# A change to a kernel

A Trainium2 kernel in Tile for eight cores. Each change is traced through the code before it is run; then its result is given, and at the end why.

## The inputs

From the reference program:

~~~python
D_MODEL = 1024
BATCH = 1
SEQ = 512
DEPTH = 1
HEAD_DIM = 64
N_BRANCHES = 4
BRANCH_WIDTH = 256
RWKV_HEADS = 4
RWKV_WIDTH = RWKV_HEADS * HEAD_DIM
RWKV_DECAY_RANK = 64
RWKV_ICL_RANK = 64
RWKV_GATE_RANK = 128
RWKV_DECAY_SCALE = 0.606531
RWKV_LN_EPS = 64e-5
RWKV_COLS = 3 * RWKV_WIDTH + RWKV_DECAY_RANK + RWKV_ICL_RANK + RWKV_GATE_RANK
DIL_PATTERNS = ((128, 1), (512, 4), (2048, 16))
DIL_GROUPS = 3
DIL_HEADS_PER_GROUP = 4
DIL_HEADS = DIL_GROUPS * DIL_HEADS_PER_GROUP
DIL_QKV = DIL_HEADS * HEAD_DIM
DIL_COLS = 3 * DIL_QKV
DIFF_HEADS = 4
DIFF_QK_DIM = 32
DIFF_V_DIM = 2 * DIFF_QK_DIM
DIFF_Q_COLS = DIFF_HEADS * 2 * DIFF_QK_DIM
DIFF_V_COLS = DIFF_HEADS * DIFF_V_DIM
DIFF_COLS = 2 * DIFF_Q_COLS + DIFF_V_COLS
DIFF_QBLOCK = 128
DIFF_SUBLN_EPS = 1e-5
CONV_CHANNELS = 256
CONV_WIDTH = 31
CONV_COLS = 2 * CONV_CHANNELS
CONV_LN_EPS = 1e-5
GATE_COLS = N_BRANCHES * D_MODEL
IN_COLS = RWKV_COLS + DIL_COLS + DIFF_COLS + CONV_COLS + GATE_COLS
~~~

## The kernel

This version passes the check below. Parts that the changes do not touch are left out, as marked.

~~~python
import numpy as np
import ml_dtypes
import concourse.bass as bass
from concourse import mybir
BF = mybir.dt.bfloat16
F32 = mybir.dt.float32
AF = mybir.ActivationFunctionType
OP = mybir.AluOpType
AX = mybir.AxisListType
GRP = [list(range(8))]
HD = ("core_a", "core_b")
A8 = ("core_a", "core_b", "hbm")
BIG = 1.0e30
DECAY = -0.606531 * 0.5
def input_shard_spec():
    return {
        "rwkv_w0": (None, HD),
        "rwkv_a0": (None, HD),
        "rwkv_k_k": (None, HD),
        "rwkv_k_a": (None, HD),
        "rwkv_ln_g": (None, HD),
        "rwkv_ln_b": (None, HD),
# ... lines 23 to 43 left out
    blk2 = np.zeros((128, 2), np.float32)
# ... lines 45 to 76 left out
def kernel(tc, ins, outs):
    nc = tc.nc
    V, S, T, G, Y = nc.vector, nc.scalar, nc.tensor, nc.gpsimd, nc.sync
# ... lines 80 to 89 left out
    wp = es.enter_context(tc.sbuf_pool(name="wp", bufs=1))
    sb = es.enter_context(tc.sbuf_pool(name="sb", bufs=2))
    s1 = es.enter_context(tc.sbuf_pool(name="s1", bufs=1))
    pp = es.enter_context(tc.psum_pool(name="pp", bufs=1))
    def pa(shape, dt=F32, tag="pa", bufs=2):
        return pp.tile(shape, dt, name=tag, tag=tag, bufs=bufs)
    PBC = (("pb", 2), ("pb", 2), ("pc", 1), ("pb", 2))
    x = ins["x"][0]
    xt = s1.tile([128, 4, 1024], BF, name="xt", tag="xt")
    gpre = cp.tile([128, 1024], BF, name="gpre")
    mats = cp.tile([128, 11, 128], BF, name="mats")
    ident = mats[:, 0, :]
    w_in = ins["w_in"][0].rearrange("(k p) n -> p k n", p=128)
    def ldx(e, t):
        e.dma_start(out=xt[:, t], in_=x[t * 128:(t + 1) * 128, :])
# ... lines 105 to 109 left out
    S.dma_start(out=mats[:, 0:1, :], in_=cb_d[:, 0:1, :])
    blk2 = cp.tile([128, 2], BF, name="blk2")
    wup = wp.tile([128, 64], BF, name="wup")
    pr = cp.tile([8, 64], BF, name="pr")
    pz = cp.tile([2, 128], BF, name="pz")
    pgb = cp.tile([4, 128], BF, name="pgb")
    for q, nm in enumerate(["rwkv_w0", "rwkv_a0", "rwkv_k_k", "rwkv_k_a"]):
        G.dma_start(out=pr[3 + q:4 + q, :], in_=ins[nm][:, :])
    G.dma_start(out=pr[7:8, :], in_=ins["rwkv_r_k"][0])
    G.dma_start(out=pz[0:2, :], in_=ins["rwkv_mu"][0, 768:1024].rearrange("(i c) -> i c", c=128))
# ... lines 120 to 125 left out
    wz = wp.tile([128, 8, 256], BF, name="wz")
    Y.dma_start(out=wz[:], in_=w_in[:, :, 768:1024])
    wrkv = wp.tile([128, 8, 3, 64], BF, name="wrkv")
# ... lines 129 to 131 left out
    watt = wp.tile([128, 8, 12, 64], BF, name="watt", tag="watt")
    for i in [1, 2, 4, 5, 0, 3, 9, 10, 7, 8, 6, 11]:
        Y.dma_start(out=watt[:, :, (0, 2, 3, 1)[i] if i < 4 else i], in_=w_in[:, :, bass.ds(64 * hd + 256 * (4 + i), 64)])
    tabs = s1.tile([128, 1792], F32, name="tabs", tag="tabs")
    Y.dma_start(out=tabs[:], in_=tab_d[bass.ds(pid, 1), :, :].rearrange("a p c -> (a p) c"))
    wconv = wp.tile([128, 8, 512], BF, name="wconv", tag="wconv")
    Y.dma_start(out=wconv[:], in_=w_in[:, :, 4096:4608])
    wg = wp.tile([128, 8, 4, 128], BF, name="wg", tag="wg")
    for n in [3, 1, 2, 0]:
        Y.dma_start(out=wg[:, :, n], in_=w_in[:, :, bass.ds(4608 + 1024 * n + 128 * pid, 128)])
    wb = wp.tile([64, 3, 4, 128], BF, name="wb")
    Y.dma_start(out=wb[:], in_=ins["w_branch"][0, 0:3].rearrange("n (h p) c -> p n h c", p=64))
    wbd = wp.tile([128, 2, 128], BF, name="wbd")
    Y.dma_start(out=wbd[:], in_=ins["w_branch"][0, 3].rearrange("(k p) c -> p k c", p=128))
    xo = cp.tile([128, 512], BF, name="xo")
    gn = {}
    for nm in ["norm_mix_post", "norm_ffn_pre", "norm_ffn_post"]:
        gn[nm] = cp.tile([128, 512], BF, name="g_" + nm)
# ... lines 150 to 153 left out
    pair = cp.tile([128, 128], F32, name="pair")
    Y.dma_start(out=pair[:], in_=pair_d[:, :])
    wout = [wp.tile([128, 8, 512], BF, name="wout%d" % u, tag=("wconv", "watt")[u]) for u in range(2)]
    wf = wp.tile([128, 2, 8, 352], BF, name="wf", tag="dgw")
    wd = wp.tile([128, 3, 1024], BF, name="wd")
    Y.dma_start(out=wd[:, 0:2, :], in_=ins["ffn_w_down"][0, 0:256].rearrange("(k p) n -> p k n", p=128))
    Y.dma_start(out=wd[0:96, 2, :], in_=ins["ffn_w_down"][0, 256:352])
    mhalf = cp.tile([128, 8], F32, name="mhalf")
    V.memset(mhalf[:], -0.5)
    ones = cp.tile([128, 128], F32, name="ones")
    V.memset(ones[:], 1.0)
    rpn = []
    def rpow(o, i, eps):
        rpn.append(0)
        e = s1.tile([128, 2], F32, name="rpe%d" % len(rpn))
        e = e[0:i.shape[0], 0:i.shape[1]]
        V.tensor_scalar(e, i, eps, None, OP.add)
        return G.tensor_tensor(o, e, mhalf[0:i.shape[0], 0:i.shape[1]], OP.pow)
    PADL = 128
    hT = s1.tile([128, 8, PADL + 512], BF, name="hT", tag="hT")
    ss = cp.tile([128, 4], F32, name="ss")
    rs = cp.tile([128, 4], F32, name="rs")
    ET = mybir.EngineType
    rsi, xgs, pts = [], [], []
    junkp = pp.tile([128, 512], F32, name="junkp", tag="pg", bufs=2)
    warm = cp.tile([128, 512], BF, name="warm")
    V.memset(warm[:], 0.0)
    V.memset(hT[:, :, 0:PADL], 0.0)
    def sq_(t):
        junk = sb.tile([128, 1024], BF, name="junk", bufs=1)
        S.activation(junk[:], xt[:, t], AF.Square, scale=1.0 / 32, accum_out=ss[:, t:t + 1])
    def rs_(t):
        return rpow(rs[:, t:t + 1], ss[:, t:t + 1], 1e-6).ins
    def xg_(t):
        xg = sb.tile([128, 1024], BF, name="xg")
        V.tensor_tensor(xg[:], xt[:, t], gpre[:], OP.mult)
        xgs.append(xg)
    def xn_(t):
        xn = sb.tile([128, 1024], BF, name="xn")
        r = V.tensor_scalar(xn[:], xgs[t][:], rs[:, t:t + 1], None, OP.mult).ins
        pt = pa([128, 8, 128], BF, *PBC[t])
        for k in range(8):
            lt = T.transpose(pt[:, k, :], xn[:, 128 * k:128 * k + 128], ident)
        pts.append(pt)
        return r, lt.ins
    def ev_(t, eng, lo, hi):
        eng(hT[:, lo:hi, PADL + 128 * t:PADL + 128 * t + 128], pts[t][:, lo:hi, :])
    with tc.manual_schedule(engines={ET.DVE, ET.Activation, ET.PE}):
        def keep(n):
            for _ in range(n):
                T.matmul(junkp[:, 0:256], lhsT=warm[:, 0:128], rhs=warm[:, 0:256], start=True, stop=True)
# ... lines 205 to 227 left out
        G.dma_start(out=pr[0:3, :], in_=ins["rwkv_mu"][0, 0:768].rearrange("(i c) -> i c", c=256)[:, bass.ds(64 * hd, 64)])
    with tc.issue_after(lastrs):
        G.dma_start(out=pgb[:, :], in_=ins["gate_bias"][0].rearrange("(i c) -> i c", c=1024)[:, bass.ds(128 * pid, 128)])
    hw = s1.tile([128, 8, 384], BF, name="hw", tag="hw")
# ... lines 232 to 235 left out
    gup = wp.tile([128, 64], BF, name="gup")
    G.dma_start(out=gup[:], in_=ins["rwkv_g_up"][0])
    ctab = cp.tile([128, 2], F32, name="ctab")
    G.dma_start(out=ctab[:], in_=core_d[bass.ds(pid, 1), :, :].rearrange("a p c -> (a p) c"))
    cw = cp.tile([34, 256], BF, name="cw")
    G.dma_start(out=cw[0:31, :], in_=ins["conv_dw_w"][0, :, 0, :])
    for i, nm in enumerate(["conv_dw_b", "conv_ln_g", "conv_ln_b"]):
        G.dma_start(out=cw[31 + i:32 + i, :], in_=ins[nm][:, :])
    lng = cp.tile([128, 64], BF, name="lng")
    G.dma_start(out=lng[:], in_=ins["rwkv_ln_g"][0].partition_broadcast(128))
    lnb = cp.tile([128, 64], BF, name="lnb")
    G.dma_start(out=lnb[:], in_=ins["rwkv_ln_b"][0].partition_broadcast(128))
# ... lines 248 to 251 left out
    prm = cp.tile([128, 8], F32, name="prm")
# ... lines 253 to 256 left out
    pzm = cp.tile([128, 2], F32, name="pzm")
# ... lines 258 to 260 left out
    omu = cp.tile([128, 3], F32, name="omu")
    V.tensor_scalar(omu[:], prm[:, 0:3], -1.0, 1.0, OP.mult, OP.add)
    omz = cp.tile([128, 2], F32, name="omz")
    V.tensor_scalar(omz[:], pzm[:, 0:2], -1.0, 1.0, OP.mult, OP.add)
    wa0 = cp.tile([128, 2], F32, name="wa0")
    V.tensor_scalar(wa0[:], prm[:, 3:5], 0.5, None, OP.mult)
    kah = cp.tile([128, 2], F32, name="kah")
# ... lines 268 to 270 left out
    HALO = 127
    zz = [None, None]
    def zproj(zi, tag="pa"):
        ps = pp.tile([128, 257], F32, name="zps", tag=tag, bufs={"pa": 2, "pg": 2}[tag])
        for k in range(8):
            zl = T.matmul(ps[:], lhsT=wz[:, k, 128 * zi:128 * zi + 128], rhs=hw[:, k, HALO:HALO + 257], start=k == 0, stop=k == 7).ins
        tm = sb.tile([128, 256], F32, name="ztm")
        S.activation(tm[:], ps[:, 1:257], AF.Identity, scale=omz[:, zi:zi + 1])
        zm = s1.tile([128, 256], BF, name="zm%d" % zi)
        V.scalar_tensor_tensor(zm[:], ps[:, 0:256], pzm[:, zi:zi + 1], tm[:], OP.mult, OP.add)
        zz[zi] = zm
        return zl
    def rkv(i, tag="pa"):
        ps = pp.tile([128, 129], F32, name="rps", tag=tag, bufs={"pa": 2, "pg": 2, "pb": 2}[tag])
        for c in range(2):
            for k in range(8):
                T.matmul(ps[64 * c:64 * c + 64, :], lhsT=wrkv[:, k, i, :], rhs=hw[:, k, HALO + 128 * c:HALO + 128 * c + 129], start=k == 0, stop=k == 7)
        tm = sb.tile([128, 128], F32, name="rtm")
        S.activation(tm[:], ps[:, 1:129], AF.Identity, scale=omu[:, i:i + 1])
        m = s1.tile([128, 128], BF, name="mix%d" % i)
        V.scalar_tensor_tensor(m[:], ps[:, 0:128], prm[:, i:i + 1], tm[:], OP.mult, OP.add)
        return m
# ... lines 293 to 302 left out
    tw = s1.tile([128, 128], F32, name="tw")
    S.activation(tw[:], psw[:], AF.Tanh, scale=0.5, bias=wa0[:, 0:1])
    ta = s1.tile([128, 128], BF, name="ta")
    S.activation(ta[:], psa[:], AF.Tanh, scale=0.5, bias=wa0[:, 1:2])
    sq = s1.tile([128, 128], BF, name="sq")
    S.activation(sq[:], km[:], AF.Square, scale=prm[:, 5:6])
    kkr = s1.tile([128, 128], BF, name="kkr")
    V.tensor_scalar(kkr[:], km[:], prm[:, 5:6], None, OP.mult)
    pss = pp.tile([128, 2], F32, name="pss", tag="pg", bufs=2)
    T.matmul(pss[:], lhsT=sq[:], rhs=blk2[:], start=True, stop=True)
    kss = s1.tile([128, 2], F32, name="kss")
    V.tensor_scalar(kss[:], pss[:], 1e-24, None, OP.max)
    krs = s1.tile([128, 2], F32, name="krs")
    krsi = G.tensor_tensor(krs[:], kss[:], mhalf[:, 0:2], OP.pow).ins
    krb = s1.tile([128, 2, 64], BF, name="krb")
    V.tensor_copy(krb[:], krs[:].unsqueeze(2).to_broadcast([128, 2, 64]))
    psr = pp.tile([128, 128], F32, name="psr", tag="pg", bufs=2)
    T.matmul(psr[:], lhsT=krb[:].rearrange("p a b -> p (a b)"), rhs=ident, start=True, stop=True)
    vm = rkv(2, "pb")
    dgw = wp.tile([128, 2, 31, 128], BF, name="dgw", tag="dgw")
    def diag_taps(m):
        G.affine_select(dgw[:, m], cwT[:, m, :].unsqueeze(2).to_broadcast([128, 31, 128]), [[0, 31], [-1, 128]], OP.is_equal, 0.0, base=0, channel_multiplier=1)
    with tc.issue_after(krsi):
        lamt = cp.tile([128, 4, 32], BF, name="lamt")
        for i, nm in enumerate(["diff_lam_q1", "diff_lam_k1", "diff_lam_q2", "diff_lam_k2"]):
            G.dma_start(out=lamt[:, i, :], in_=ins[nm][0].partition_broadcast(128))
        sublg = cp.tile([128, 64], BF, name="sublg")
        G.dma_start(out=sublg[:], in_=ins["diff_subln_g"][0].partition_broadcast(128))
    cc = s1.tile([128, 129], F32, name="cc")
    V.memset(cc[:, 0:1], 0.0)
    V.tensor_tensor_scan(cc[:, 1:129], ones[:], tw[:], 0.0, OP.add, OP.add)
    winc = s1.tile([128, 128], BF, name="winc")
    wexc = s1.tile([128, 128], BF, name="wexc")
    winv = s1.tile([128, 128], BF, name="winv")
    wend = s1.tile([128, 1], F32, name="wend")
# ... lines 338 to 341 left out
    kkn = s1.tile([128, 128], BF, name="kkn")
    V.tensor_tensor(kkn[:], kkr[:], psr[:], OP.mult)
    an = s1.tile([128, 128], BF, name="an")
    V.tensor_scalar(an[:], ta[:], -0.5, -0.5, OP.mult, OP.add)
    q1 = s1.tile([128, 128], BF, name="q1")
    V.tensor_scalar(q1[:], ta[:], kah[:, 0:1], kah[:, 1:2], OP.mult, OP.add)
    kp = s1.tile([128, 128], BF, name="kp")
    V.tensor_tensor(kp[:], km[:], q1[:], OP.mult)
    bet = s1.tile([128, 128], BF, name="bet")
    V.tensor_tensor(bet[:], kkn[:], an[:], OP.mult)
    ar = s1.tile([128, 2, 128], BF, name="ar")
    V.tensor_tensor(ar[:, 0, :], kkn[:], wexc[:], OP.mult)
    V.tensor_tensor(ar[:, 1, :], rm[:], winc[:], OP.mult)
    bk = s1.tile([128, 2, 128], BF, name="bk")
    V.tensor_tensor(bk[:, 0, :], bet[:], winv[:], OP.mult)
    V.tensor_tensor(bk[:, 1, :], kp[:], winv[:], OP.mult)
    bkh = s1.tile([128, 2, 128], BF, name="bkh")
    V.tensor_scalar(bkh[:], bk[:], wend[:, 0:1], None, OP.mult)
    rk = s1.tile([128, 128], BF, name="rk")
    V.scalar_tensor_tensor(rk[:], rm[:], prm[:, 7:8], kp[:], OP.mult, OP.mult)
    ptt = pp.tile([128, 4, 128], BF, name="ptt", tag="tr", bufs=1)
# ... lines 363 to 366 left out
    tkm = s1.tile([128, 4, 128], BF, name="tkm")
    av = s1.tile([128, 2, 2, 64], BF, name="av")
    S.copy(tkm[:, 1:4, :], ptt[:, 1:4, :])
    S.copy(av[:, :, 0, :], ptt[:, 0, :].rearrange("p (c f) -> p c f", c=2))
    abT, akT, qbT, qkT, X0, lev1 = [], [], [], [], [], []
    TG = ("pa", "pg")
# ... lines 373 to 381 left out
    for c in range(2):
        pm, pm2 = pms[c]
        xm = [s1.tile([128, 128], BF, name="xm%d_%d" % (c, q)) for q in range(2)]
        ml = s1.tile([128, 128], BF, name="ml%d_1" % c)
# ... lines 386 to 390 left out
    mts = [s1.tile([128, 2, 2, 128], BF, name="mt%d" % c) for c in range(2)]
# ... lines 392 to 399 left out
    pcw = pp.tile([128, 2, 34], F32, name="pcw", tag="tr", bufs=1)
    for m in range(2):
        T.matmul(pcw[:, m, :], lhsT=cw[:, 128 * m:128 * m + 128], rhs=ident[0:34, 0:34], start=True, stop=True)
    cwT = s1.tile([128, 2, 31], BF, name="cwT")
    S.activation(cwT[:], pcw[:, :, 0:31], AF.Identity, scale=0.5)
    cpar = cp.tile([128, 2, 3], F32, name="cpar")
    S.copy(cpar[:, :, 0:1], pcw[:, :, 31:32])
    S.activation(cpar[:, :, 1:3], pcw[:, :, 32:34], AF.Identity, scale=0.5)
    lev = [[None, lev1[0]] + [None] * 5, [None, lev1[1]] + [None] * 5]
    for l in range(2, 7):
        for c in range(2):
            ml = s1.tile([128, 128], BF, name="ml%d_%d" % (c, l))
            lastml = G.tensor_tensor(ml[:], abT[c], mats[:, 3 + l, :], OP.mult).ins
            lev[c][l] = ml
    wd1 = s1.tile([64, 1], F32, name="wd1")
    dg = s1.tile([64, 2, 64], F32, name="dg")
    rt1 = s1.tile([64, 128], BF, name="rt1")
    with tc.issue_after(lastml):
        G.tensor_copy(wd1[:], wend[64:128, :])
        G.tensor_scalar(dg[:, 0, :], ident[0:64, 0:64], wend[0:64, 0:1], None, OP.mult)
        G.tensor_scalar(dg[:, 1, :], ident[0:64, 0:64], wd1[:, 0:1], None, OP.mult)
        G.tensor_copy(rt1[:], ar[64:128, 1, :])
        diag_taps(0)
        diag_taps(1)
    pk = pp.tile([128, 2, 64], F32, name="pk", tag="tr", bufs=1)
    for c in range(2):
        T.matmul(pk[:, c, :], lhsT=akT[c], rhs=tkm[:, 1, 64 * c:64 * c + 64], start=True, stop=True)
    S.copy(av[:, :, 1, :], pk[:])
    cur = X0
    for l in range(1, 7):
        zs = []
        for c in range(2):
            pz_ = pa([128, 128], tag=TG[c])
            T.matmul(pz_[:], lhsT=ident, rhs=ident, start=True, stop=False)
            if l == 1:
                T.matmul(pz_[:], lhsT=lev[c][l][:], rhs=ident, start=False, stop=False)
            T.matmul(pz_[:], lhsT=lev[c][l][:], rhs=cur[c][0][:], start=False, stop=True)
            z = sb.tile([128, 128], BF, name="z%d" % c)
            (V.tensor_copy if c == 0 else S.copy)(z[:], pz_[:])
            zs.append(z)
        nxt = []
        for c in range(2):
            cpf = V.tensor_copy if c == 0 else S.copy
            xy = [sb.tile([128, 128], BF, name="xy%d_%d" % (c, q)) for q in range(2)]
            if l < 6:
# ... lines 445 to 458 left out
    m12, gT, qT = [], [None, None], []
    for c in range(2):
        p12 = pa([128, 128], tag=TG[c])
        T.matmul(p12[:], lhsT=cur[c][1][:], rhs=av[:, c].rearrange("p a b -> p (a b)"), start=True, stop=True)
        m = s1.tile([128, 2, 64], BF, name="m12_%d" % c)
        (V.tensor_copy if c == 0 else S.copy)(m[:].rearrange("p a b -> p (a b)"), p12[:])
        m12.append(m)
    def hmat(ph, c, stop):
        cs = slice(64 * c, 64 * c + 64)
        T.matmul(ph, lhsT=tkm[:, 3, cs], rhs=tkm[:, 1, cs], start=True, stop=False)
        T.matmul(ph, lhsT=tkm[:, 2, cs], rhs=m12[c][:, 1, :], start=False, stop=stop)
    def gmat(c):
        pgq = pa([64, 64], tag=TG[c])
        T.matmul(pgq[:], lhsT=m12[c][:, 0, :], rhs=tkm[:, 2, 64 * c:64 * c + 64], start=True, stop=True)
        g = s1.tile([64, 64], BF, name="gT%d" % c)
        V.tensor_tensor(g[:], pgq[:], dg[:, c, :], OP.add)
        gT[c] = g
    ph = pa([64, 64])
    hmat(ph[:], 0, True)
    h0b = s1.tile([64, 64], BF, name="h0b")
# ... lines 479 to 483 left out
    est = s1.tile([64, 64], BF, name="est")
    V.tensor_copy(est[:], pe_[:])
    rst = s1.tile([64, 8, 64], BF, name="rst")
    def xchg(o, i, **kw):
        with tc.collective(replica_groups=GRP, shared_outs=[o], sems=1) as cx:
            (recv,) = cx.sems
            inc = cx.remote_dma_broadcast_einops(o, i, remote_sem=recv, **kw)
            cx.wait_inc(recv, inc, acquire=[o])
    XP = "R (t p) f -> S p R (t f)"
    xchg(rst[:], est[:], repeat="R p f -> S p R f")
    def proj(ps, w, rhs):
        for k in range(8):
            T.matmul(ps, lhsT=w(k), rhs=rhs(k), start=k == 0, stop=k == 7)
    pb = lambda shape, dt=F32: pa(shape, dt, tag="pb", bufs=2)
    ps = pb([128, 256])
    proj(ps[:], lambda k: watt[:, k, 2:4, :], lambda k: hw[:, k, 128:384])
    q1_ = s1.tile([64, 256], BF, name="q1_")
    q2_ = s1.tile([64, 256], BF, name="q2_")
    S.activation(q1_[:], ps[0:64, :], AF.Identity, scale=-0.125)
    S.activation(q2_[:], ps[64:128, :], AF.Identity, scale=-0.125)
    ps = pb([128, 512])
    proj(ps[:], lambda k: watt[:, k, 4:6, :], lambda k: hT[:, k, PADL:PADL + 512])
    k1_ = s1.tile([64, 512], BF, name="k1_")
    k2_ = s1.tile([64, 512], BF, name="k2_")
    S.copy(k1_[:], ps[0:64, :])
    S.copy(k2_[:], ps[64:128, :])
    ps = pa([128, 384], tag="pc", bufs=1)
    proj(ps[:], lambda k: watt[:, k, 0:2, :], lambda k: hw[:, k, :])
    q0 = s1.tile([64, 256], BF, name="q0")
    for t in range(2):
        S.activation(q0[:, 128 * t:128 * t + 128].rearrange("p (r i) -> p r i", r=4), ps[0:64, 128 + 128 * t:256 + 128 * t].rearrange("p (i r) -> p r i", r=4), AF.Identity, scale=-0.125)
    k0 = s1.tile([64, 384], BF, name="k0")
    S.copy(k0[:], ps[64:128, :])
    ps = pb([128, 512])
    proj(ps[:], lambda k: watt[:, k, 9:11, :], lambda k: hT[:, k, PADL:PADL + 512])
    dqt = s1.tile([64, 2, 128], BF, name="dqt")
# ... lines 520 to 522 left out
    dkt = s1.tile([64, 512], BF, name="dkt")
    S.copy(dkt[:], ps[64:128, :])
    ps = pb([128, 4, 128])
    for r in range(4):
        proj(ps[:, r, :], lambda k: hT[:, k, PADL + r:PADL + 512:4], lambda k: watt[:, k, 7:9, :])
    v12 = s1.tile([128, 4, 128], BF, name="v12")
    S.copy(v12[:], ps[:])
    ps = pa([128, 7, 64], tag="pc", bufs=1)
    for t in range(3):
        proj(ps[:, t, :], lambda k: hw[:, k, 128 * t:128 * t + 128], lambda k: watt[:, k, 6, :])
    for t in range(4):
        proj(ps[:, 3 + t, :], lambda k: hT[:, k, PADL + 128 * t:PADL + 128 * t + 128], lambda k: watt[:, k, 11, :])
    v0 = s1.tile([128, 7, 64], BF, name="v0")
    S.copy(v0[:], ps[:])
    hc = s1.tile([128, 8, 96], BF, name="hc")
    V.tensor_copy(hc[:], hT[:, :, bass.ds(64 * pid + 96, 96)])
    pg = lambda shape, dt=F32: pa(shape, dt, tag="pg", bufs=2)
    gbh = cp.tile([128, 4], F32, name="gbh")
    sin = s1.tile([64, 2, 64], BF, name="sin")
    lamp = s1.tile([128, 4], F32, name="lamp")
    ljunk = s1.tile([128, 2, 32], F32, name="ljunk")
    nlam = s1.tile([128, 1], F32, name="nlam")
    with tc.issue_after(llast):
        ps = pg([128, 4])
        T.matmul(ps[:], lhsT=pgb[:, :], rhs=ident[0:4, 0:4], start=True, stop=True)
        S.activation(gbh[:], ps[:], AF.Identity, scale=0.5)
    gmat(0)
    for c in range(2):
        pq_ = pg([64, 128])
        T.matmul(pq_[:], lhsT=m12[c][:, 0, :], rhs=qbT[c], start=True, stop=True)
        q = s1.tile([64, 128], BF, name="qT%d" % c)
        V.tensor_tensor(q[:], pq_[:], ar[0:64, 1, :] if c == 0 else rt1[:], OP.add)
        qT.append(q)
    psb = pg([128, 2])
    T.matmul(psb[:], lhsT=rk[:], rhs=blk2[:], start=True, stop=True)
    bon = s1.tile([128, 2], F32, name="bon")
    V.tensor_copy(bon[:], psb[:])
    obias = s1.tile([128, 2, 64], F32, name="obias")
    gt = s1.tile([128, 4, 512], BF, name="gt")
    ct = s1.tile([128, 2, 96], F32, name="ct")
    cu = s1.tile([128, 2, 96], BF, name="cu")
    cv = s1.tile([128, 2, 64], F32, name="cv")
    cq = s1.tile([128, 2, 64], F32, name="cq")
    cst = s1.tile([64, 8], F32, name="cst")
    cdg = s1.tile([64, 2, 64], F32, name="cdg")
    cth = s1.tile([128, 2, 64], F32, name="cth")
    ydT = s1.tile([128, 2, 64], BF, name="ydT")
    Rd = s1.tile([128, 8, 128], BF, name="Rd")
    queue = []
    bank = {}
    def put(cost, f, *a):
        queue.append((cost, f, a))
    def bankof(key, mk):
        if key not in bank:
            bank[key] = mk()
        return bank[key]
    def cproj(m, k):
        p = bankof("cp", lambda: pg([128, 4, 96]))
        T.matmul(p[:, m, :], lhsT=wconv[:, k, 128 * m:128 * m + 128], rhs=hc[:, k, :], start=k == 0, stop=k == 7)
    def cglu():
        S.activation(ct[:], bank["cp"][:, 2:4, :], AF.Tanh, scale=0.5)
        V.scalar_tensor_tensor(cu[:], ct[:], 1.0, bank["cp"][:, 0:2, :], OP.add, OP.mult)
    def ctap(m, q):
        p = bankof("cv", lambda: pg([128, 2, 64]))
        T.matmul(p[:, m, :], lhsT=dgw[:, m, q, :], rhs=cu[:, m, q + 2:q + 66], start=q == 0, stop=q == 30)
    def cev():
        for m in range(2):
            S.activation(cv[:, m, :], bank["cv"][:, m, :], AF.Identity, bias=cpar[:, m, 0:1])
        S.activation(cq[:], cv[:], AF.Square)
    def cstat():
        p = pa([64, 2])
        for q, src in enumerate((cv, cq)):
            for m in range(2):
                T.matmul(p[:, q:q + 1], lhsT=src[:, m, :], rhs=ones[:, 0:1], start=m == 0, stop=m == 1)
        S.activation(cst[:, 0:2], p[:], AF.Identity, scale=1.0 / 256)
        G.tensor_tensor(cst[:, 2:3], cst[:, 0:1], cst[:, 0:1], OP.mult)
        G.tensor_tensor(cst[:, 3:4], cst[:, 1:2], cst[:, 2:3], OP.subtract)
        G.tensor_scalar(cst[:, 6:7], cst[:, 3:4], 1e-5, None, OP.add)
        G.tensor_tensor(cst[:, 4:5], cst[:, 6:7], mhalf[0:64, 0:1], OP.pow)
        G.tensor_tensor(cst[:, 5:6], cst[:, 0:1], cst[:, 4:5], OP.mult)
    def cdiag():
        for q in range(2):
            S.activation(cdg[:, q, :], ident[0:64, 0:64], AF.Identity, scale=cst[:, 4 + q:5 + q])
    def cnorm():
        p = pa([128, 2, 64])
        T.matmul(p[:].rearrange("p a b -> p (a b)"), lhsT=ones[0:64, :], rhs=cdg[:].rearrange("p a b -> p (a b)"), start=True, stop=True)
        V.tensor_tensor(cv[:], cv[:], p[:, 0:1, :].to_broadcast([128, 2, 64]), OP.mult)
        V.tensor_tensor(cv[:], cv[:], p[:, 1:2, :].to_broadcast([128, 2, 64]), OP.subtract)
        for m in range(2):
            S.activation(cv[:, m, :], cv[:, m, :], AF.Identity, scale=cpar[:, m, 1:2], bias=cpar[:, m, 2:3])
    def cact():
        S.activation(cth[:], cv[:], AF.Tanh)
        V.scalar_tensor_tensor(ydT[:], cth[:], 1.0, cv[:], OP.add, OP.mult)
    def gmm(n, k):
        p = bankof(("g", n), lambda: pg([128, 512]))
        T.matmul(p[:], lhsT=wg[:, k, n, :], rhs=hT[:, k, PADL:PADL + 512], start=k == 0, stop=k == 7)
    def gev(n):
        S.activation(gt[:, n, :], bank[("g", n)][:], AF.Tanh, scale=0.5, bias=gbh[:, n:n + 1])
    for m in range(4):
        for k in range(8):
            put(0.07, cproj, m, k)
    put(-1, cglu)
    for m in range(2):
        for q in range(31):
            put(0.055, ctap, m, q)
    put(-1, cev)
    put(-1, cstat)
    put(-1, cdiag)
    put(-1, cnorm)
    put(-1, cact)
    gq = [(n, k) for n in (1, 0, 3, 2) for k in range(8)]
    def fill(g, us):
        t, stop = 0.0, False
        n = min(g, len(gq))
        while n or (queue and t < us and not stop):
            if n:
                n -= 1
                c_ = gq.pop(0)
                gmm(*c_)
                if c_[1] == 7:
                    gev(c_[0])
            left = us - t if n == 0 else (us - t) / (n + 1)
            u = 0.0
            while queue and u < left and not stop:
                c_, f, a_ = queue.pop(0)
                f(*a_)
                u += max(c_, 0.0)
                stop = c_ < 0
            t += u
    def qperm(ap):
        return ap.rearrange("p (i r) -> p r i", r=4)
    yb = s1.tile([128, 2, 64], BF, name="yb")
    lb = s1.tile([128, 2], F32, name="lb")
    rb = s1.tile([128, 2], F32, name="rb")
    ybT = s1.tile([128, 128], BF, name="ybT")
    Rb = s1.tile([64, 8, 256], BF, name="Rb")
    yc = s1.tile([128, 2, 64], BF, name="yc")
    ld = s1.tile([128, 2, 2], F32, name="ld")
    rd = s1.tile([128, 2, 2], F32, name="rd")
    ocs = s1.tile([128, 2, 64], F32, name="ocs")
    css = s1.tile([128, 2], F32, name="css")
    crs = s1.tile([128, 2], F32, name="crs")
    ycT = s1.tile([128, 128], BF, name="ycT")
    Rc = s1.tile([64, 8, 256], BF, name="Rc")
    ao = pa([128, 6, 64], tag="pc", bufs=1)
    AW = (512, 512, 256, 256, 512, 512)
    TO = (0, 512, 1024, 1024, 1280, 1280)
    at = {}
    def score(i):
        W = AW[i]
        sA = pb([128, W])
        if i < 2:
            T.matmul(sA[:, 0:256], lhsT=q0[:, 128 * i:128 * i + 128], rhs=k0[:, 128 * i:128 * i + 256], start=True, stop=True)
            for gi, (qq, kk) in enumerate(((q1_, k1_), (q2_, k2_))):
                for r in range(4):
                    T.matmul(sA[32 * r:32 * r + 32, 256 + 128 * gi:384 + 128 * gi], lhsT=qq[:, 128 * i + r:128 * i + 128:4], rhs=kk[:, r::4], start=True, stop=True, tile_position=(0, 32 * r))
        else:
            ti, m = (i - 2) // 2, i % 2
            T.matmul(sA[:], lhsT=dqt[32 * m:32 * m + 32, ti, :], rhs=dkt[32 * m:32 * m + 32, 0:W], start=True, stop=True)
        ns = sb.tile([128, 512], F32, name="ns")
        nm = sb.tile([128, 1], F32, name="nm")
        V.tensor_tensor_reduce(ns[:, 0:W], sA[:], tabs[:, TO[i]:TO[i] + W], 1.0, 3.0e38, OP.add, OP.min, nm[:, 0:1])
        at[i] = (ns, nm)
    def soft(i):
        W = AW[i]
        ns, nm = at[i]
        P = sb.tile([128, 512], BF, name="P")
        lsum = lb[:, i:i + 1] if i < 2 else ld[:, (i - 2) // 2, i % 2:i % 2 + 1]
        S.activation(P[:, 0:W], ns[:, 0:W], AF.Exp, scale=-1.0, bias=nm[:, 0:1], accum_out=lsum)
        at[i] = P
    trt = [None]
    def tposes(i, eng):
        if i % 2 == 0:
            trt[0] = pp.tile([128, 2, 4, 128], BF, name="ptp", tag="tr", bufs=1)
        nb = AW[i] // 128
        pt_ = trt[0][:, i % 2]
        for b in range(nb):
            T.transpose(pt_[:, b, :], at[i][:, 128 * b:128 * b + 128], ident)
        pT = sb.tile([128, 4, 128], BF, name="pTs", bufs=3)
        eng(pT[:, 0:nb, :], pt_[:, 0:nb, :])
        at[i] = pT
    def pv(i):
        pT = at[i]
        if i < 2:
            T.matmul(ao[:, i, :], lhsT=pT[:, 0, :], rhs=v0[:, i, :], start=True, stop=False, skip_group_check=True)
            T.matmul(ao[:, i, :], lhsT=pT[:, 1, :], rhs=v0[:, i + 1, :], start=False, stop=False, skip_group_check=True)
            for r in range(4):
                for gi in range(2):
                    T.matmul(ao[32 * r:32 * r + 32, i, :], lhsT=pT[:, 2 + gi, 32 * r:32 * r + 32], rhs=v12[:, r, 64 * gi:64 * gi + 64], start=False, stop=(gi == 1), tile_position=(0, 32 * r), skip_group_check=True)
        else:
            nb = AW[i] // 128
            for b in range(nb):
                T.matmul(ao[:, i, :], lhsT=pT[:, b, :], rhs=v0[:, 3 + b, :], start=b == 0, stop=b == nb - 1, skip_group_check=True)
    def dout(ti):
        V.reciprocal(rd[:, ti, :], ld[:, ti, :])
        V.tensor_scalar(rd[:, ti, 1:2], rd[:, ti, 1:2], nlam[:, 0:1], None, OP.mult)
        oc0 = sb.tile([128, 64], F32, name="oc0")
        V.tensor_scalar(oc0[:], ao[:, 2 + 2 * ti, :], rd[:, ti, 0:1], None, OP.mult)
        V.scalar_tensor_tensor(ocs[:, ti, :], ao[:, 3 + 2 * ti, :], rd[:, ti, 1:2], oc0[:], OP.mult, OP.add)
        oj = sb.tile([128, 64], F32, name="oj")
        S.activation(oj[:], ocs[:, ti, :], AF.Square, scale=0.125, accum_out=css[:, ti:ti + 1])
    tz = s1.tile([128, 256], BF, name="tz")
    ogain = s1.tile([128, 2, 64], F32, name="ogain")
    ol = s1.tile([128, 2, 64], F32, name="ol")
    ost = s1.tile([128, 2, 6], F32, name="ost")
    omv = s1.tile([128, 2, 2], F32, name="omv")
    orr = s1.tile([128, 2], F32, name="orr")
    ya = s1.tile([128, 2, 64], BF, name="ya")
    yaT = s1.tile([128, 128], BF, name="yaT")
    Ra = s1.tile([64, 8, 256], BF, name="Ra")
    def zmix(part):
        zi = 1
        if part == 0:
            ps = pg([128, 257])
            for k in range(8):
                T.matmul(ps[:], lhsT=wz[:, k, 128:256], rhs=hw[:, k, HALO:HALO + 257], start=k == 0, stop=k == 7)
            tm = sb.tile([128, 256], F32, name="ztm")
            S.activation(tm[:], ps[:, 1:257], AF.Identity, scale=omz[:, zi:zi + 1])
            bank["z"] = (ps, tm)
        else:
            ps, tm = bank["z"]
            V.scalar_tensor_tensor(tz[:], ps[:, 0:256], pzm[:, zi:zi + 1], tm[:], OP.mult, OP.add)
            S.activation(tz[:], tz[:], AF.Tanh, scale=0.5)
    def poq_(c):
        T.matmul(poq[:, c, :], lhsT=qbT[c], rhs=m12[c][:, 1, :], start=True, stop=False)
        T.matmul(poq[:, c, :], lhsT=qkT[c], rhs=tkm[:, 1, 64 * c:64 * c + 64], start=False, stop=False)
        return T.matmul(poq[:, c, :], lhsT=qT[c][:], rhs=sin[:, c, :], start=False, stop=True).ins
    with tc.manual_schedule(engines={ET.PE, ET.DVE, ET.Activation}):
        pst = pa([64, 64])
        hmat(pst[:], 0, False)
        score(0)
        sini = V.tensor_scalar(sin[:, 0, :], rst[:, bass.ds(2 * hd, 1), :].rearrange("p a b -> p (a b)"), ctab[0:64, 0:1], None, OP.mult).ins
        fill(2, 0)
        T.matmul(pst[:], lhsT=gT[0][:], rhs=sin[:, 0, :], start=False, stop=True)
        V.tensor_copy(sin[:, 1, :], pst[:])
        zmix(0)
        soft(0)
        poq = pa([128, 2, 64])
        poq_(0)
        poqlast = poq_(1)
        score(1)
        zmix(1)
        for c in range(2):
            V.bn_stats(ost[:, c, :], poq[:, c, :])
            V.bn_aggr(omv[:, c, :], ost[:, c, :])
        rpow(orr[:], omv[:, :, 1], 64e-5)
        fill(2, 0.5)
        soft(1)
        tposes(0, V.tensor_copy)
        V.tensor_scalar(tz[:], tz[:], 0.5, 0.5, OP.mult, OP.add)
        fill(2, 0.5)
        for c in range(2):
            V.scalar_tensor_tensor(obias[:, c, :], tkm[:, 1, 64 * c:64 * c + 64], bon[:, c:c + 1], lnb[:], OP.mult, OP.add)
        pgt = pa([128, 2, 64])
        for c in range(2):
            T.matmul(pgt[:, c, :], lhsT=tz[:, 128 * c:128 * c + 128], rhs=gup[:], start=True, stop=True)
        score(2)
        pv(0)
        V.tensor_tensor(ogain[:], pgt[:], lng[:].unsqueeze(1).to_broadcast([128, 2, 64]), OP.mult)
        V.tensor_tensor(obias[:], obias[:], pgt[:], OP.mult)
        tposes(1, S.copy)
        soft(2)
        for c in range(2):
            V.tensor_scalar(ol[:, c, :], poq[:, c, :], omv[:, c, 0:1], orr[:, c:c + 1], OP.subtract, OP.mult)
        fill(2, 0.5)
        score(3)
        soft(3)
        V.tensor_tensor(ol[:], ol[:], ogain[:], OP.mult)
        V.tensor_tensor(ya[:], ol[:], obias[:], OP.add)
        pv(1)
        fill(2, 0.5)
# ... lines 794 to 796 left out
        tposes(2, V.tensor_copy)
        pta = pa([128, 128], BF)
        T.transpose(pta[:], ya[:].rearrange("p a b -> p (a b)"), ident)
        S.copy(yaT[:], pta[:])
        score(4)
        soft(4)
        for m in range(2):
            V.scalar_tensor_tensor(ljunk[:, m, :], lamt[:, 2 * m, :], 1.0, lamt[:, 2 * m + 1, :], OP.mult, OP.mult, accum_out=lamp[:, m:m + 1])
        S.activation(lamp[:, 2:4], lamp[:, 0:2], AF.Exp)
        fill(2, 0.6)
        ptb = pa([128, 128], BF)
        T.transpose(ptb[:], yb[:].rearrange("p a b -> p (a b)"), ident)
        V.tensor_copy(qperm(ybT[:]), ptb[:].rearrange("p (r i) -> p r i", r=4))
        pv(2)
        tposes(3, V.tensor_copy)
        V.scalar_tensor_tensor(nlam[:], lamp[:, 3:4], -0.2, lamp[:, 2:3], OP.add, OP.subtract)
        V.tensor_scalar(sublg[:], sublg[:], 0.8, None, OP.mult)
        fill(2, 0.6)
        score(5)
        soft(5)
        pv(3)
        dout(0)
        fill(2, 0.6)
        tposes(4, V.tensor_copy)
        fill(3, 0.9)
        pv(4)
        tposes(5, V.tensor_copy)
        fill(2, 1.0)
        pv(5)
        dout(1)
        rpow(crs[:], css[:], 1e-5)
        fill(2, 3.0)
        for ti in range(2):
            V.scalar_tensor_tensor(yc[:, ti, :], ocs[:, ti, :], crs[:, ti:ti + 1], sublg[:], OP.mult, OP.mult)
        fill(2, 3.0)
        ptc = pa([128, 128], BF)
        T.transpose(ptc[:], yc[:].rearrange("p a b -> p (a b)"), ident)
        V.tensor_copy(ycT[:], ptc[:])
        while queue or gq:
            fill(2, 3.0)
    def ldw(dst, src, after):
        d = Y.dma_start(out=dst, in_=src).ins
        tc.add_manual_dep(d, after.name, mybir.DependencyInfo(mybir.DependencyClass.Sync, mybir.DependencyReason.DATA), reason="weights behind the exchanges")
    ldw(wout[0][:], ins["w_out"][0, :, 0:512].rearrange("(k p) n -> p k n", p=128), sini)
    ldw(wout[1][:], ins["w_out"][0, :, 512:1024].rearrange("(k p) n -> p k n", p=128), sini)
    YP = dict(repeat=XP, sizes={"t": 2})
    with tc.collective(replica_groups=GRP, shared_outs=[Rb[:], Rd[:], Rc[:], Ra[:]], sems=4) as cx:
        jobs = [(Ra, yaT[:], YP), (Rb, ybT[:], YP), (Rd, ydT[:].rearrange("p a b -> p (a b)"), dict(repeat="R p f -> S p R f")), (Rc, ycT[:], YP)]
        incs = [cx.remote_dma_broadcast_einops(o[:], i_, remote_sem=cx.sems[q], **kw) for q, (o, i_, kw) in enumerate(jobs)]
        for q, (o, i_, kw) in enumerate(jobs):
            cx.wait_inc(cx.sems[q], incs[q], acquire=[o[:]])
    def warmup(after, n):
        with tc.issue_after(after):
            wps = pp.tile([128, 256], F32, name="wps", tag="pg", bufs=2)
            for _ in range(n):
                T.matmul(wps[:], lhsT=warm[:, 0:128], rhs=warm[:, 0:256], start=True, stop=True)
    mg = s1.tile([128, 4, 512], BF, name="mg")
    acc = None
    for n, R in ((1, Rb), (0, Ra), (3, Rd), (2, Rc)):
        ps = pa([128, 512]) if n != 2 else pb([128, 512])
        if n == 3:
            for m in range(2):
                T.matmul(ps[:], lhsT=wbd[:, m, :], rhs=Rd[:, :, 64 * m:64 * m + 64], start=m == 0, stop=m == 1)
        else:
            for j in range(2):
                po3 = ps[:].rearrange("p (t c) -> p t c", c=128)
                dst = po3[:, 2 * j:2 * j + 2, :] if n != 2 else (po3[:, 0::3, :] if j == 0 else po3[:, 1:3, :])
                for h in range(4):
                    lm = T.matmul(dst, lhsT=wb[:, n, h, :], rhs=R[:, 2 * h + j, :], start=h == 0, stop=h == 3).ins
        mgi = V.scalar_tensor_tensor(mg[:, n, :], gt[:, n, :], 1.0, ps[:], OP.add, OP.mult).ins
        if acc is None:
            acc = mg[:, n, :]
        else:
            nacc = sb.tile([128, 512], BF, name="macc")
            V.tensor_tensor(nacc[:], acc, mg[:, n, :], OP.add)
            acc = nacc[:]
    mT = s1.tile([128, 8, 64], BF, name="mT")
# ... lines 874 to 882 left out
    st = s1.tile([128, 4], F32, name="st")
    jk = s1.tile([128, 4, 512], BF, name="jk", tag="hw")
    S.activation(jk[:, 1, :], xo[:], AF.Square, scale=1.0 / 32, accum_out=st[:, 1:2])
    S.activation(jk[:, 0, :], po_[:], AF.Square, scale=1.0 / 32, accum_out=st[:, 0:1])
    og = s1.tile([128, 512], F32, name="og")
# ... lines 888 to 893 left out
    sts = s1.tile([128, 4], F32, name="sts")
    r1 = s1.tile([128, 1], F32, name="r1")
    rpow(r1[:], stp[:, 0:1], 4e-6)
    V.tensor_copy(sts[:], stp[:])
    x1 = s1.tile([128, 512], F32, name="x1")
    ms = s1.tile([128, 2], F32, name="ms")
# ... lines 900 to 902 left out
    r2 = s1.tile([128, 1], F32, name="r2")
    rpow(r2[:], ms[:, 1:2], 1e-6)
    V.scalar_tensor_tensor(x1[:], og[:], r1[:, 0:1], xo[:], OP.mult, OP.add)
    h2 = s1.tile([128, 512], BF, name="h2")
    hp = s1.tile([128, 4, 128], BF, name="hp")
    for q in range(2):
        V.scalar_tensor_tensor(h2[:, 256 * q:256 * q + 256], x1[:, 256 * q:256 * q + 256], r2[:, 0:1], gn["norm_ffn_pre"][:, 256 * q:256 * q + 256], OP.mult, OP.mult)
        pth = pp.tile([128, 2, 128], BF, name="pth", tag="tr", bufs=1)
# ... lines 911 to 914 left out
    H2 = s1.tile([128, 4, 8, 128], BF, name="H2", tag="xt")
# ... lines 916 to 919 left out
    act = s1.tile([128, 3, 512], BF, name="act", tag="tabs")
    MW = (128, 128, 96)
    accs = []
    for m, tg in enumerate((("pa", "pa"), ("pb", "pb"), ("pc", "pg"))):
        accs.append([pp.tile([128, 512], F32, name="ff%d%d" % (m, g), tag=tg[g], bufs={"pa": 2, "pb": 2, "pc": 1, "pg": 2}[tg[g]]) for g in range(2)])
    def ffmm(i, m):
        mw = MW[m]
        for g in range(2):
            for u in range(2):
                T.matmul(accs[m][g][0:mw, :], lhsT=wf[:, g, 4 * u + i, 128 * m:128 * m + mw], rhs=H2[:, i, :, 64 * u:64 * u + 64], start=(i == 0 and u == 0), stop=(i == 3 and u == 1))
    part = wp.tile([128, 2, 4, 512], BF, name="part", tag="wg")
    FR = s1.tile([128, 8, 512], BF, name="FR", tag="hT")
    sv = "p (s t q) -> p s t q"
    with tc.manual_schedule(engines={ET.PE}):
        for i in range(4):
            for m in range(3):
                ffmm(i, m)
                if i == 3:
                    mw = MW[m]
                    sg = sb.tile([128, 512], BF, name="sg")
# ... lines 940 to 943 left out
        def down(q, m):
            u, t = order[q]
            mw = MW[m]
            T.matmul(pds[q][:], lhsT=act[0:mw, m, 128 * t:128 * t + 128], rhs=wd[0:mw, m, 512 * u:512 * u + 512], start=m == 0, stop=m == 2)
        def newpd(q):
            tg, nb = (("pg", 2), ("pa", 2), ("pa", 2), ("pb", 2))[q % 4]
            pds.append(pp.tile([128, 512], F32, name="pd", tag=tg, bufs=nb))
# ... lines 951 to 967 left out
                tot += cx.remote_dma_broadcast_einops(FR[64 * u + 32 * tp:64 * u + 32 * tp + 32, :, :], part[:, u, 2 * tp:2 * tp + 2], remote_sem=cx.sems[0], rearrange="R (S q) t f -> S (t q) R f", sizes={"S": 8})
# ... lines 969 to 972 left out
    st3 = s1.tile([128, 1], F32, name="st3")
    S.activation(jk[:, 0, :], pf[:], AF.Square, scale=1.0 / 32, accum_out=st3[:])
    fo = s1.tile([128, 512], F32, name="fo")
# ... lines 976 to 978 left out
    r3 = s1.tile([128, 1], F32, name="r3")
    rpow(r3[:], p3[:], 1e-6)
    fb = s1.tile([128, 512], BF, name="fb")
    V.scalar_tensor_tensor(fb[:], fo[:], r3[:, 0:1], x1[:], OP.mult, OP.add)
    OR = s1.tile([128, 8, 512], BF, name="OR", tag="xt")
# ... lines 984 to 992 left out
~~~

## The check

Each version is built for the chip and then run in the instruction-level simulator with its race detector on. The run must end, and the outputs must be finite and agree with the reference within bounds. A version can fail by a data race, a semaphore race, a deadlock, NaN or inf, wrong values, a read of memory that it has not written, or a refusal by the build. The simulator fills memory that was never written with NaN and refuses most reads of bytes that still belong to an earlier tile. Tile gives a tile its slot at its first write; tiles of one tag take their slots in the order in which the code first writes them, while other ready work may be reordered; a deadlock over slots is found when the kernel is built. The race detector takes semaphore waits and drains, with what follows from them, as order. Queue order serves between TensorE's matmuls and transposes, except in the row-tile case below; on another engine it does not order a compute instruction's write after an earlier compute instruction's read, whatever the distance. It also counts as data races, when nothing orders them, two engines on one PSUM bank and 32-partition quadrant, reads included; two matmuls from different row tiles of one tiling mode into one bank and quadrant; and two Pool instructions in which different Q7 cores both read or both write the same 16 partitions, the cores being counted from each operand's start partition. A wait on an engine's compute instruction covers its earlier compute instructions. Most reads of SBUF or PSUM bytes last written under another tensor's name are refused, padding included.

## Change 1, to the kernel above

~~~diff
--- before.py
+++ after.py
@@ -413,18 +413,23 @@
             lev[c][l] = ml
     wd1 = s1.tile([64, 1], F32, name="wd1")
     dg = s1.tile([64, 2, 64], F32, name="dg")
-    rt1 = s1.tile([64, 128], BF, name="rt1")
+    rt1 = s1.tile([64, 2, 128], BF, name="rt1")
     with tc.issue_after(lastml):
         G.tensor_copy(wd1[:], wend[64:128, :])
         G.tensor_scalar(dg[:, 0, :], ident[0:64, 0:64], wend[0:64, 0:1], None, OP.mult)
         G.tensor_scalar(dg[:, 1, :], ident[0:64, 0:64], wd1[:, 0:1], None, OP.mult)
-        G.tensor_copy(rt1[:], ar[64:128, 1, :])
+        G.tensor_copy(rt1[:, 0, :], ar[0:64, 1, :])
+        G.tensor_copy(rt1[:, 1, :], ar[64:128, 1, :])
         diag_taps(0)
         diag_taps(1)
     pk = pp.tile([128, 2, 64], F32, name="pk", tag="tr", bufs=1)
     for c in range(2):
         T.matmul(pk[:, c, :], lhsT=akT[c], rhs=tkm[:, 1, 64 * c:64 * c + 64], start=True, stop=True)
     S.copy(av[:, :, 1, :], pk[:])
+    psb = pp.tile([128, 2], F32, name="psb", tag="tr", bufs=1)
+    T.matmul(psb[:], lhsT=rk[:], rhs=blk2[:], start=True, stop=True)
+    bon = s1.tile([128, 2], F32, name="bon")
+    S.copy(bon[:], psb[:])
     cur = X0
     for l in range(1, 7):
         zs = []
@@ -542,21 +547,13 @@
     lamp = s1.tile([128, 4], F32, name="lamp")
     ljunk = s1.tile([128, 2, 32], F32, name="ljunk")
     nlam = s1.tile([128, 1], F32, name="nlam")
-    with tc.issue_after(llast):
-        ps = pg([128, 4])
-        T.matmul(ps[:], lhsT=pgb[:, :], rhs=ident[0:4, 0:4], start=True, stop=True)
-        S.activation(gbh[:], ps[:], AF.Identity, scale=0.5)
     gmat(0)
+    pq_ = pg([64, 2, 128])
     for c in range(2):
-        pq_ = pg([64, 128])
-        T.matmul(pq_[:], lhsT=m12[c][:, 0, :], rhs=qbT[c], start=True, stop=True)
-        q = s1.tile([64, 128], BF, name="qT%d" % c)
-        V.tensor_tensor(q[:], pq_[:], ar[0:64, 1, :] if c == 0 else rt1[:], OP.add)
-        qT.append(q)
-    psb = pg([128, 2])
-    T.matmul(psb[:], lhsT=rk[:], rhs=blk2[:], start=True, stop=True)
-    bon = s1.tile([128, 2], F32, name="bon")
-    V.tensor_copy(bon[:], psb[:])
+        T.matmul(pq_[:, c, :], lhsT=m12[c][:, 0, :], rhs=qbT[c], start=True, stop=True)
+    qTt = s1.tile([64, 2, 128], BF, name="qTt")
+    V.tensor_tensor(qTt[:], pq_[:], rt1[:], OP.add)
+    qT = [qTt[:, 0, :], qTt[:, 1, :]]
     obias = s1.tile([128, 2, 64], F32, name="obias")
     gt = s1.tile([128, 4, 512], BF, name="gt")
     ct = s1.tile([128, 2, 96], F32, name="ct")
@@ -581,7 +578,10 @@
         T.matmul(p[:, m, :], lhsT=wconv[:, k, 128 * m:128 * m + 128], rhs=hc[:, k, :], start=k == 0, stop=k == 7)
     def cglu():
         S.activation(ct[:], bank["cp"][:, 2:4, :], AF.Tanh, scale=0.5)
+    def cglu2():
         V.scalar_tensor_tensor(cu[:], ct[:], 1.0, bank["cp"][:, 0:2, :], OP.add, OP.mult)
+    def gap():
+        pass
     def ctap(m, q):
         p = bankof("cv", lambda: pg([128, 2, 64]))
         T.matmul(p[:, m, :], lhsT=dgw[:, m, q, :], rhs=cu[:, m, q + 2:q + 66], start=q == 0, stop=q == 30)
@@ -622,15 +622,20 @@
         for k in range(8):
             put(0.07, cproj, m, k)
     put(-1, cglu)
+    put(-1, cglu2)
+    put(-1, gap)
     for m in range(2):
         for q in range(31):
             put(0.055, ctap, m, q)
     put(-1, cev)
+    put(-1, gap)
     put(-1, cstat)
+    put(-1, gap)
     put(-1, cdiag)
+    put(-1, gap)
     put(-1, cnorm)
     put(-1, cact)
-    gq = [(n, k) for n in (1, 0, 3, 2) for k in range(8)]
+    gq = [(n, k) for n in (0, 1, 2, 3) for k in range(8)]
     def fill(g, us):
         t, stop = 0.0, False
         n = min(g, len(gq))
@@ -746,94 +751,98 @@
     def poq_(c):
         T.matmul(poq[:, c, :], lhsT=qbT[c], rhs=m12[c][:, 1, :], start=True, stop=False)
         T.matmul(poq[:, c, :], lhsT=qkT[c], rhs=tkm[:, 1, 64 * c:64 * c + 64], start=False, stop=False)
-        return T.matmul(poq[:, c, :], lhsT=qT[c][:], rhs=sin[:, c, :], start=False, stop=True).ins
+        return T.matmul(poq[:, c, :], lhsT=qT[c], rhs=sin[:, c, :], start=False, stop=True).ins
     with tc.manual_schedule(engines={ET.PE, ET.DVE, ET.Activation}):
         pst = pa([64, 64])
         hmat(pst[:], 0, False)
         score(0)
         sini = V.tensor_scalar(sin[:, 0, :], rst[:, bass.ds(2 * hd, 1), :].rearrange("p a b -> p (a b)"), ctab[0:64, 0:1], None, OP.mult).ins
-        fill(2, 0)
+        fill(2, 0.3)
         T.matmul(pst[:], lhsT=gT[0][:], rhs=sin[:, 0, :], start=False, stop=True)
         V.tensor_copy(sin[:, 1, :], pst[:])
+        soft(0)
         zmix(0)
-        soft(0)
         poq = pa([128, 2, 64])
         poq_(0)
         poqlast = poq_(1)
         score(1)
-        zmix(1)
+        tposes(0, V.tensor_copy)
         for c in range(2):
             V.bn_stats(ost[:, c, :], poq[:, c, :])
             V.bn_aggr(omv[:, c, :], ost[:, c, :])
         rpow(orr[:], omv[:, :, 1], 64e-5)
-        fill(2, 0.5)
+        zmix(1)
         soft(1)
-        tposes(0, V.tensor_copy)
+        ps = pa([128, 4])
+        T.matmul(ps[:], lhsT=pgb[:, :], rhs=ident[0:4, 0:4], start=True, stop=True)
+        S.activation(gbh[:], ps[:], AF.Identity, scale=0.5)
+        fill(2, 0.8)
+        pv(0)
+        score(2)
         V.tensor_scalar(tz[:], tz[:], 0.5, 0.5, OP.mult, OP.add)
-        fill(2, 0.5)
         for c in range(2):
             V.scalar_tensor_tensor(obias[:, c, :], tkm[:, 1, 64 * c:64 * c + 64], bon[:, c:c + 1], lnb[:], OP.mult, OP.add)
+        soft(2)
+        tposes(1, S.copy)
+        for c in range(2):
+            V.tensor_scalar(ol[:, c, :], poq[:, c, :], omv[:, c, 0:1], orr[:, c:c + 1], OP.subtract, OP.mult)
+        fill(1, 0.4)
         pgt = pa([128, 2, 64])
         for c in range(2):
             T.matmul(pgt[:, c, :], lhsT=tz[:, 128 * c:128 * c + 128], rhs=gup[:], start=True, stop=True)
-        score(2)
-        pv(0)
+        score(3)
+        soft(3)
         V.tensor_tensor(ogain[:], pgt[:], lng[:].unsqueeze(1).to_broadcast([128, 2, 64]), OP.mult)
         V.tensor_tensor(obias[:], obias[:], pgt[:], OP.mult)
-        tposes(1, S.copy)
-        soft(2)
-        for c in range(2):
-            V.tensor_scalar(ol[:, c, :], poq[:, c, :], omv[:, c, 0:1], orr[:, c:c + 1], OP.subtract, OP.mult)
-        fill(2, 0.5)
-        score(3)
-        soft(3)
+        fill(1, 0.5)
+        pv(1)
         V.tensor_tensor(ol[:], ol[:], ogain[:], OP.mult)
         V.tensor_tensor(ya[:], ol[:], obias[:], OP.add)
-        pv(1)
-        fill(2, 0.5)
+        tposes(2, V.tensor_copy)
+        fill(2, 0.7)
         V.reciprocal(rb[:], lb[:])
         for t in range(2):
             V.tensor_scalar(yb[:, t, :], ao[:, t, :], rb[:, t:t + 1], None, OP.mult)
-        tposes(2, V.tensor_copy)
         pta = pa([128, 128], BF)
         T.transpose(pta[:], ya[:].rearrange("p a b -> p (a b)"), ident)
         S.copy(yaT[:], pta[:])
+        pv(2)
         score(4)
         soft(4)
+        tposes(3, V.tensor_copy)
         for m in range(2):
             V.scalar_tensor_tensor(ljunk[:, m, :], lamt[:, 2 * m, :], 1.0, lamt[:, 2 * m + 1, :], OP.mult, OP.mult, accum_out=lamp[:, m:m + 1])
         S.activation(lamp[:, 2:4], lamp[:, 0:2], AF.Exp)
-        fill(2, 0.6)
+        fill(2, 0.7)
         ptb = pa([128, 128], BF)
         T.transpose(ptb[:], yb[:].rearrange("p a b -> p (a b)"), ident)
         V.tensor_copy(qperm(ybT[:]), ptb[:].rearrange("p (r i) -> p r i", r=4))
-        pv(2)
-        tposes(3, V.tensor_copy)
+        pv(3)
+        score(5)
+        soft(5)
         V.scalar_tensor_tensor(nlam[:], lamp[:, 3:4], -0.2, lamp[:, 2:3], OP.add, OP.subtract)
         V.tensor_scalar(sublg[:], sublg[:], 0.8, None, OP.mult)
-        fill(2, 0.6)
-        score(5)
-        soft(5)
-        pv(3)
+        fill(2, 0.7)
+        tposes(4, V.tensor_copy)
+        fill(2, 0.7)
         dout(0)
-        fill(2, 0.6)
-        tposes(4, V.tensor_copy)
-        fill(3, 0.9)
         pv(4)
         tposes(5, V.tensor_copy)
-        fill(2, 1.0)
+        fill(2, 0.8)
         pv(5)
+        fill(1, 0.3)
         dout(1)
         rpow(crs[:], css[:], 1e-5)
-        fill(2, 3.0)
+        fill(2, 2.0)
         for ti in range(2):
             V.scalar_tensor_tensor(yc[:, ti, :], ocs[:, ti, :], crs[:, ti:ti + 1], sublg[:], OP.mult, OP.mult)
-        fill(2, 3.0)
+        fill(2, 2.0)
+        fill(2, 2.0)
         ptc = pa([128, 128], BF)
         T.transpose(ptc[:], yc[:].rearrange("p a b -> p (a b)"), ident)
         V.tensor_copy(ycT[:], ptc[:])
         while queue or gq:
-            fill(2, 3.0)
+            fill(2, 2.0)
     def ldw(dst, src, after):
         d = Y.dma_start(out=dst, in_=src).ins
         tc.add_manual_dep(d, after.name, mybir.DependencyInfo(mybir.DependencyClass.Sync, mybir.DependencyReason.DATA), reason="weights behind the exchanges")
@@ -841,7 +850,7 @@
     ldw(wout[1][:], ins["w_out"][0, :, 512:1024].rearrange("(k p) n -> p k n", p=128), sini)
     YP = dict(repeat=XP, sizes={"t": 2})
     with tc.collective(replica_groups=GRP, shared_outs=[Rb[:], Rd[:], Rc[:], Ra[:]], sems=4) as cx:
-        jobs = [(Ra, yaT[:], YP), (Rb, ybT[:], YP), (Rd, ydT[:].rearrange("p a b -> p (a b)"), dict(repeat="R p f -> S p R f")), (Rc, ycT[:], YP)]
+        jobs = [(Ra, yaT[:], YP), (Rb, ybT[:], YP), (Rc, ycT[:], YP), (Rd, ydT[:].rearrange("p a b -> p (a b)"), dict(repeat="R p f -> S p R f"))]
         incs = [cx.remote_dma_broadcast_einops(o[:], i_, remote_sem=cx.sems[q], **kw) for q, (o, i_, kw) in enumerate(jobs)]
         for q, (o, i_, kw) in enumerate(jobs):
             cx.wait_inc(cx.sems[q], incs[q], acquire=[o[:]])
@@ -852,11 +861,11 @@
                 T.matmul(wps[:], lhsT=warm[:, 0:128], rhs=warm[:, 0:256], start=True, stop=True)
     mg = s1.tile([128, 4, 512], BF, name="mg")
     acc = None
-    for n, R in ((1, Rb), (0, Ra), (3, Rd), (2, Rc)):
-        ps = pa([128, 512]) if n != 2 else pb([128, 512])
+    for n, R in ((0, Ra), (1, Rb), (2, Rc), (3, Rd)):
+        ps = pa([128, 512]) if n < 2 else pb([128, 512])
         if n == 3:
             for m in range(2):
-                T.matmul(ps[:], lhsT=wbd[:, m, :], rhs=Rd[:, :, 64 * m:64 * m + 64], start=m == 0, stop=m == 1)
+                lm = T.matmul(ps[:], lhsT=wbd[:, m, :], rhs=Rd[:, :, 64 * m:64 * m + 64], start=m == 0, stop=m == 1).ins
         else:
             for j in range(2):
                 po3 = ps[:].rearrange("p (t c) -> p t c", c=128)
~~~

### Trace

1. The hunks in order.
- `rt1` becomes [64, 2, 128], with one more Pool copy, from `ar[0:64, 1, :]`.
- `psb`/`bon` move before the level loop: tag `tr` (1 buf) instead of `pg`, and `S.copy` instead of `V.tensor_copy`.
- The `gbh` block leaves `issue_after(llast)`. The two `pq_` tiles become one [64, 2, 128] tile, and `qT` is two slices of `qTt`.
- `cglu` splits into `cglu` and `cglu2`; `gap` entries join the queue; `gq` becomes (0, 1, 2, 3).
- `poq_` uses `qT[c]` without `[:]`.
- The manual schedule is reordered. The first fill goes from `fill(2, 0)` to `fill(2, 0.3)`, and `gbh` is computed after `soft(1)` in a `pa` tile.
- The jobs swap Rc and Rd with their positional semaphores. The merge order becomes 0, 1, 2, 3, with `pb` for n of 2 and 3.

2. Can the Pool copies into `rt1` collide? `G.tensor_copy(rt1[:, 0, :], ar[0:64, 1, :])` reads partitions 0-63 with cores 0-3. The next copy reads 64-127, counted from its own start, also with cores 0-3. Both write partitions 0-63 of `rt1` in disjoint columns, by the same cores. Both reads of `ar` cover disjoint partitions, so neither rule on shared partitions is met. `ar[:, 1, :]` is written earlier by `V.tensor_tensor(ar[:, 1, :], ...)`.

3. Is `psb` under `tr` safe? `rk` comes from the `V.scalar_tensor_tensor(rk[:], ...)` line above, and `blk2` is already read by the `pss` matmul. The single `tr` slot passes from `pk`, read by `S.copy(av[:, :, 1, :], pk[:])`, to `psb`, read by `S.copy(bon[:], psb[:])`, and then to `ptp`. Each tile has its reader directly behind it, so the slot frees. ScalarE may read PSUM.

4. Does the joint `pq_` lose data? It takes 2 × 128 × 4 = 1024 bytes, half a bank. The matmul for c = 1 has `start=True` in the same bank and quadrants. The Trainium skill's PSUM page states that such a start clears the written-bits and not the data, and c = 0 is already a finished group of one matmul in other columns. `V.tensor_tensor(qTt[:], pq_[:], rt1[:], OP.add)` has one PSUM input, and all three shapes are [64, 2, 128]. `qT[c]` is already an access pattern of [64, 128], so `lhsT=qT[c]` fits.

5. Can a gate evaluation read `gbh` before it is written? The first `gev` follows the eighth `gmm`. Before the `gbh` lines only `fill(2, 0.3)` runs, which issues (0,0) and (0,1). The write therefore precedes every reader in code order.

6. What does the first fill put into the `pg` slots? With g = 2, `n = min(2, 32) = 2`.
- First trip: n becomes 1 and `gmm(0, 0)` runs. `bankof(("g", 0), ...)` makes a `pg` tile, first written here. `left = (0.3 - 0) / 2 = 0.15`. The queue begins with `cproj` at 0.07, so u goes 0.07, 0.14, 0.21: three calls. The first, `cproj(0, 0)`, makes the `cp` tile, also `pg`.
- Second trip: n becomes 0 and `gmm(0, 1)` runs. t is 0.21 and left is 0.09, so two more `cproj` calls run, u reaches 0.14 and t reaches 0.35.
- Then n is 0 and t is not below 0.3, so the fill ends.

Tag `pg` has `bufs=2`, and tiles `g0` and `cp` occupy both slots.

7. What asks for `pg` next? `pst` and the matmul into it use `pa`, and `soft(0)` takes no PSUM tile. Then `zmix(0)` runs `ps = pg([128, 257])` and writes it with `T.matmul(ps[:], lhsT=wz[:, k, 128:256], ...)`. This is a third live `pg` tile.

8. Can either occupant be released before that matmul? `g0` is last read by `gev(0)`, which is called only when `c_[1] == 7`, behind `gmm(0, 2)` to `gmm(0, 7)`. The next fill is `fill(2, 0.8)`, which stands after `zmix(0)`, `poq_`, `score(1)` and `zmix(1)`. `cp` is last read by `cglu2`, which follows all 32 `cproj` entries; 27 of them remain, again in fills behind `zmix(0)`. Both releases therefore depend on TensorE instructions that come later in the code.

9. Could those matmuls go ahead of `zmix(0)`? The block is `tc.manual_schedule(engines={ET.PE, ET.DVE, ET.Activation})`, with PE among its engines, so the TensorE stream there is taken in the written order. The blocked z matmul then holds back every later `gmm` and `cproj`. The cycle is: z waits for a `pg` slot, the slot waits for `gev(0)` or `cglu2`, and these wait for PE work behind z.

10. Did the earlier version have the same demand? With `fill(2, 0)`, `left` is 0 on both trips, so no `cproj` ran and `cp` was not created. `g1` held one slot and z took the other. z was last read by the `V.scalar_tensor_tensor(tz[:], ...)` of `zmix(1)`, before `fill(2, 0.5)` first created `cp`. At most two tiles were live. The 0.3 creates the third demand.

11. Do the remaining hunks bring an earlier fault? `gap` touches nothing. In the jobs, the semaphore index, `incs[q]` and the acquired buffer all come from the same tuple, so swapping Rc and Rd keeps them paired. In the merge, two tiles each come from `pa` and `pb`, and each is read by its `mgi` line. None of these stands ahead of the slot cycle.

12. Forecast: the slot cycle on `pg` follows from fixed Python arithmetic and fixed program order, so it does not depend on timing. It should appear when the kernel is built, as a deadlock at the first z matmul of `zmix(0)`, before any numerical result exists. No competing fault was found. The remaining doubt is whether the manual schedule holds PE strictly to code order.

Verdict before the run: it deadlocks (chance of passing: 4 in 100).

### Result

The version deadlocked.

~~~text
concourse.bass_interp.DeadlockException: Deadlock detected!
Tile jk_1426 (needed by I-1427, InstActivation from kernel.py::894) is waiting for a slot of tag 'hw' of pool 's1' (bufs=1); all of that tag's slots are held by hw_310.
Tile wout0_186 (needed by I-1324, InstDMACopy from kernel.py::847) is waiting for a slot of tag 'wconv' of pool 'wp' (bufs=1); all of that tag's slots are held by wconv_161.
Tile pg_982 (needed by I-983, InstMatmult from kernel.py::743) is waiting for a slot of tag 'pg' (without tag= or offset=, a tile's tag is its name) of pool 'pp' (bufs=2); all of that tag's slots are held by pg_969, pg_971.
If the tiles on a line above must be live at the same time, raise bufs= for their tag or give some of them another tag.
Core 0, ins I-984, InstMatmult from kernel.py::743 deadlocked waiting for instruction I-983, InstMatmult from kernel.py::743 to start in instruction I-984
Core 0, ins I-985, InstMatmult from kernel.py::743 deadlocked waiting for instruction I-984, InstMatmult from kernel.py::743 to start in instruction I-985
Core 0, ins I-992, InstActivation from kernel.py::745 deadlocked waiting for instruction I-990, InstMatmult from kernel.py::743 to complete in instruction I-992
Core 0, ins I-994, InstMatmult from kernel.py::752 deadlocked waiting for instruction I-990, InstMatmult from kernel.py::743 to start in instruction I-994
Core 0, ins I-995, InstMatmult from kernel.py::753 deadlocked waiting for instruction I-994, InstMatmult from kernels/tile
~~~

## Trying a fix

Steps 6 to 9 found this: pg_982, at line 743, is the z tile of `zmix(0)`, and pg_969 and pg_971 are `g0` and `cp`. The wconv and hw lines follow from it. z needs a slot outside `pg`; `pa` has one there, so `fill(2, 0.3)` can stay.

~~~diff
--- before.py
+++ after.py
@@ -739,5 +739,5 @@
         zi = 1
         if part == 0:
-            ps = pg([128, 257])
+            ps = pa([128, 257])
             for k in range(8):
                 T.matmul(ps[:], lhsT=wz[:, k, 128:256], rhs=hw[:, k, HALO:HALO + 257], start=k == 0, stop=k == 7)
~~~

The z tile takes 1028 bytes of a `pa` bank. `pst` and z fill the two slots; `poq` takes that of `pst`, whose last reader writes `sin[:, 1, :]`, and the `gbh` tile takes z's after `zmix(1)`. `pgt` follows. Tag `pg` then carries only one gate tile beside `cp` or `cv`. The new risk is a third live `pa` tile, and the count shows none. A second fault hidden behind the deadlock is the larger doubt. Chance of passing: 87 in 100.

The patched version passed the check.

The run confirms that the cycle on `pg` is gone and that no second fault stood behind it in the simulator; it was not run on a chip. The patch cures the fault and keeps every hunk. z gives up its `pg` slot and shares `pa` with `pst`, `poq` and the `gbh` tile. "z needs a slot outside `pg`" holds only while 0.3 stays: with `fill(2, 0)` no `cproj` comes before z, and z could keep its `pg` slot. That follows from the count; no run tried it.

## Why change 1 failed

The deciding rule comes from the `pg` lambda and the message: tag `pg` has `bufs=2`, and a third live tile must wait for a slot. Before the change, `fill(2, 0)` issued no `cproj`, and `zmix(1)` read z before `cp` existed.

The build stops while the instructions are being ordered, so no program exists and nothing reaches a chip.

The trace in hindsight. The forecast was right, and steps 6 to 9 decided it. The result settles the open doubt in step 12: the message shows each later TensorE instruction that it prints in full waiting for the one before it to start, so PE keeps code order in the manual schedule. The patched version, which keeps all the hunks, agrees with steps 2 to 5 and 11, which found no fault there, though no run tested those hunks alone. Steps 6 to 9 did not rest on left-out lines; step 3 followed the `tr` slot from `psb` to `ptp` across some that are not printed.

To carry over. When a change adds or moves work in a block that keeps TensorE in written order, count the live tiles of each PSUM tag at every first write.
